# A change to a kernel

A Trainium2 kernel in Tile. Each change is traced through the code before it is run; then its result is given, and at the end why.

## The inputs

From the reference program:

~~~python
D_MODEL = 1024
BATCH = 1
SEQ = 512
DEPTH = 2
MIX_WIDTH = D_MODEL
CONV_WIDTH = MIX_WIDTH // 2
ATT_WIDTH = MIX_WIDTH - CONV_WIDTH
HEAD_DIM = 64
N_ATT_HEADS = ATT_WIDTH // HEAD_DIM
N_CONV_GROUPS = CONV_WIDTH // HEAD_DIM
CONV_K = 3
N_MEM = 256
N_XHEADS = 4
XHEAD_DIM = D_MODEL // N_XHEADS
D_FF = 2816
Q_BLOCK = 128
EPS = 1e-6
IN_COLS = 3 * CONV_WIDTH + 3 * ATT_WIDTH + N_ATT_HEADS
SPLITS = [CONV_WIDTH, 2 * CONV_WIDTH, 3 * CONV_WIDTH,
          3 * CONV_WIDTH + ATT_WIDTH, 3 * CONV_WIDTH + 2 * ATT_WIDTH,
          3 * CONV_WIDTH + 3 * ATT_WIDTH]
kernel_name = "hybrid_conv_fox_macaron_memxattn"
_drawn_inputs = setup_inputs
def setup_inputs(seed: int = 0) -> dict:
    key = jax.random.key(seed)
    ks = jax.random.split(key, 24)
    f32 = jnp.float32
    def w(k, shape, fan_in):
        return jax.random.normal(k, shape, f32) * (fan_in ** -0.5)
    def gain(k, shape):
        return 1.0 + 0.1 * jax.random.normal(k, shape, f32)
    return {
        "x": jax.random.normal(ks[0], (BATCH, SEQ, D_MODEL), f32),
        "mem": jax.random.normal(ks[1], (BATCH, N_MEM, D_MODEL), f32),
        "g_ffn1": gain(ks[2], (DEPTH, D_MODEL)),
        "w_ffn1_gu": w(ks[3], (DEPTH, D_MODEL, 2 * D_FF), D_MODEL),
        "w_ffn1_down": w(ks[4], (DEPTH, D_FF, D_MODEL), D_FF),
        "g_mix": gain(ks[5], (DEPTH, D_MODEL)),
        "w_mix_in": w(ks[6], (DEPTH, D_MODEL, IN_COLS), D_MODEL),
        "w_conv": w(ks[7], (DEPTH, CONV_K, CONV_WIDTH), CONV_K),
        "b_f": 2.0 + 0.5 * jax.random.normal(ks[8], (DEPTH, N_ATT_HEADS), f32),
        "g_conv_out": gain(ks[9], (DEPTH, CONV_WIDTH)),
        "g_att_out": gain(ks[10], (DEPTH, ATT_WIDTH)),
        "w_mix_out": w(ks[11], (DEPTH, MIX_WIDTH, D_MODEL), MIX_WIDTH),
        "g_xattn": gain(ks[12], (DEPTH, D_MODEL)),
        "g_mem": gain(ks[13], (DEPTH, D_MODEL)),
        "w_xq": w(ks[14], (DEPTH, D_MODEL, D_MODEL), D_MODEL),
        "w_xkv": w(ks[15], (DEPTH, D_MODEL, 2 * D_MODEL), D_MODEL),
        "w_xo": w(ks[16], (DEPTH, D_MODEL, D_MODEL), D_MODEL),
        "g_ffn2": gain(ks[17], (DEPTH, D_MODEL)),
        "w_ffn2_gu": w(ks[18], (DEPTH, D_MODEL, 2 * D_FF), D_MODEL),
        "w_ffn2_down": w(ks[19], (DEPTH, D_FF, D_MODEL), D_FF),
        "g_final": gain(ks[20], (D_MODEL,)),
    }
def setup_inputs(seed=0):
    import zlib
    import numpy as np
    out = dict(_drawn_inputs(seed))
    spreads = {}
    factors = {'g_xattn': 5.229, 'g_mem': 3.328}
    for name, (base, spread) in spreads.items():
        noise = np.random.default_rng([zlib.crc32(name.encode()), seed]).standard_normal(out[name].shape)
        drawn = base * np.exp(spread * noise) if base else spread * noise
        out[name] = __import__('jax').numpy.asarray(drawn.astype(out[name].dtype))
    for name, factor in factors.items():
        out[name] = (out[name] * factor).astype(out[name].dtype)
    return out
~~~

## The kernel

This version passes the check below. Parts that the changes do not touch are left out, as marked.

~~~python
from contextlib import ExitStack
import concourse.bass as bass
import concourse.tile as tile
from concourse import mybir
from concourse._compat import with_exitstack
F32 = mybir.dt.float32
F32R = mybir.dt.float32r
AF = mybir.ActivationFunctionType
ALU = mybir.AluOpType
AX = mybir.AxisListType
PSUM = bass.MemoryType.PSUM
P = 128
D = 1024
S = 512
NM = 256
DEPTH = 2
DFF = 2816
KD = D // P
CW = 512
NT = S // P
NH = 8
NXH = 4
EPS = 1e-6
CHUNKS = (256, 512, 512, 512, 512, 512)
C_ID, C_ONE, C_MASK, C_COEF = 0, 128, 256, 768
N_COEF = 12
N_CONST = C_COEF + N_COEF
BIG_BUFS = 12
UNIT_BUFS = 3
AHEAD = 2
T_BUFS = 56
class Weights:
    def __init__(self, nc, big_pool, unit_pool):
        self.nc, self.big_pool, self.unit_pool = nc, big_pool, unit_pool
        self.raws, self.units, self.limits = [], [], []
        self.loaded = self.freed = self.split = self.taken = 0
        self.tiles, self.ready = {}, {}
        self.limit, self.slow = 0, 0
    def big(self, shape, dt=F32):
        return self.big_pool.tile(
            list(shape), dt, name="big", tag="big", padded_shape=[P, 1024 // shape[2] , shape[2]]
        )
    def raw(self, w, k0, nk, *cols):
        limit = self.limit
        if self.slow:
            self.slow -= 1
            limit = min(limit, self.limits[-1])
        self.limits.append(limit)
        self.raws.append((w, k0, nk, cols))
        return len(self.raws) - 1
    def unit(self, r, pre=None, after=None):
        self.units.append((r, pre, after or (lambda: self.free(r))))
    def block(self, w, k0, nk, *cols):
        self.unit(self.raw(w, k0, nk, *cols))
    def quads(self, w, c0, n):
        r, tmp = {}, {}
        def raw(q, h):
            r[q, h] = self.raw(w, 2 * h + (4 if q[0] == "2" else 0), 2, (c0 + (DFF if q[1] == "2" else 0), n))
        def tt(out, a, b, op):
            self.nc.vector.tensor_tensor(out=out, in0=a, in1=b, op=op)
            return out
        def block(q, h):
            return self.tiles[r[q, h]]
        def keep():
            pass
        def t3(h):
            tmp[h] = self.big((P, 2, n))
            return tt(tmp[h], block("22", h), block("12", h), ALU.subtract)
        def t2(h):
            return tt(tmp[h], tmp[h], block("11", h), ALU.add)
        def t1(h):
            return tt(block("11", h), block("12", h), block("11", h), ALU.subtract)
        def t4(h):
            return tt(block("21", h), block("21", h), tmp.pop(h), ALU.subtract)
        def freeing(*qs):
            return lambda: [self.free(r[q]) for q in qs]
        def product(i):
            for h in range(2):
                if i == 1:
                    raw("11", h)
                    self.unit(r["11", h], None, keep)
                elif i == 7:
                    raw("22", h)
                    raw("12", h)
                    self.unit(None, lambda h=h: t3(h), keep)
                elif i == 2:
                    raw("21", h)
                    self.unit(r["21", h], None, keep)
                elif i == 6:
                    self.unit(None, lambda h=h: t2(h), keep)
                elif i == 5:
                    self.unit(None, lambda h=h: t1(h), freeing(("11", h), ("12", h)))
                elif i == 4:
                    self.unit(None, lambda h=h: t4(h), freeing(("21", h)))
                else:
                    self.unit(r["22", h], None, freeing(("22", h)))
        return product
    def free(self, r):
        del self.tiles[r]
        self.freed += 1
        self.load()
    def load(self, most=None):
        while self.loaded < len(self.raws) and self.loaded - self.freed < self.limits[self.loaded]:
            if most is not None and self.loaded >= most:
                break
            w, k0, nk, cols = self.raws[self.loaded]
            t = self.big((P, nk, sum(n for _, n in cols)))
            at = 0
            for c0, n in cols:
                self.nc.sync.dma_start(
                    out=t[:, :, at : at + n],
                    in_=w[k0 * P : (k0 + nk) * P, c0 : c0 + n].rearrange("(k p) c -> p k c", p=P),
                )
                at += n
            self.tiles[self.loaded] = t
            self.loaded += 1
    def prefetch(self, n=AHEAD):
        while self.split < len(self.units) and self.split < self.taken + n:
            r, pre, after = self.units[self.split]
            src = pre() if pre else self.tiles[r]
            hi, lo = (
                self.unit_pool.tile(list(src.shape), F32R, name=e, tag=e, padded_shape=[P, 1024 // src.shape[2], src.shape[2]])
                for e in ("whi", "wlo")
            )
            self.nc.scalar.copy(out=hi, in_=src)
            self.nc.vector.tensor_tensor(out=lo, in0=src, in1=hi.bitcast(F32), op=ALU.subtract)
            self.ready[self.split] = (hi, lo)
            self.split += 1
            after()
    def take(self):
        self.prefetch(1)
        u = self.ready.pop(self.taken)
        self.taken += 1
        self.prefetch()
        return u
@with_exitstack
def trunk(ctx, tc, a, consts, out):
    nc = tc.nc
    cpool = ctx.enter_context(tc.tile_pool(name="cpool", bufs=1))
    big_pool = ctx.enter_context(tc.tile_pool(name="big", bufs=BIG_BUFS))
    unit_pool = ctx.enter_context(tc.tile_pool(name="unit", bufs=UNIT_BUFS))
    tpool = ctx.enter_context(tc.tile_pool(name="t", bufs=T_BUFS))
    spool = ctx.enter_context(tc.tile_pool(name="small", bufs=8))
    pspool = ctx.enter_context(tc.tile_pool(name="ps", bufs=8, space=PSUM))
    def T(dt=F32, shape=(P, 512)):
        return tpool.tile(list(shape), dt, name="t", tag="t")
    def SM(n):
        return spool.tile([P, n], F32, name="s", tag="s", padded_shape=[P, 8])
    def PS():
        return pspool.tile([P, 512], F32, name="ps", tag="ps")
    mm = nc.tensor.matmul
    def mm3(ps, lhs, rhs, first, last):
        pairs = ((lhs[0], rhs[0]), (lhs[0], rhs[1]), (lhs[1], rhs[0]))
        for i, (x, y) in enumerate(pairs):
            mm(ps, x, y, start=first and i == 0, stop=last and i == 2)
    def split(src, shape=(P, 512), n=None):
        hi, lo = T(F32R, shape), T(F32R, shape)
        h, l = (hi, lo) if n is None else (hi[:, :n], lo[:, :n])
        nc.scalar.copy(out=h, in_=src)
        nc.vector.tensor_tensor(out=l, in0=src, in1=h.bitcast(F32), op=ALU.subtract)
        return hi, lo
    def split_scaled(src, col, shape=(P, 512), hi=None, lo=None):
        if hi is None:
            hi, lo = T(F32R, shape), T(F32R, shape)
        nc.scalar.activation(out=hi, in_=src, func=AF.Copy, scale=col)
        nc.vector.scalar_tensor_tensor(
            out=lo, in0=src, scalar=col, in1=hi.bitcast(F32), op0=ALU.mult, op1=ALU.subtract
        )
        return hi, lo
    cst = cpool.tile([P, N_CONST], F32, name="cst")
    nc.sync.dma_start(out=cst[:, :C_MASK], in_=consts[:, :C_MASK])
    ident = cst[:, C_ID : C_ID + P]
    ones = cst[:, C_ONE : C_ONE + P]
    def coef(i, n=1):
        return cst[:, C_COEF + i : C_COEF + i + n]
    names = ("g_ffn1", "g_mix", "g_xattn", "g_mem", "g_ffn2")
    grow = cpool.tile([P, P], F32, name="grow")
    gcol = cpool.tile([P, P], F32, name="gcol")
    grow1 = cpool.tile([16, P], F32, name="grow1")
    nc.scalar.dma_start(out=grow1, in_=a["g_ffn1"].rearrange("l (j p) -> (l j) p", p=P))
    bf_row = cpool.tile([1, DEPTH * NH], F32, name="bf_row")
    def load_small():
        for i, n in enumerate(names):
            if i:
                nc.scalar.dma_start(
                    out=grow[16 * i : 16 * i + 16, :], in_=a[n].rearrange("l (j p) -> (l j) p", p=P)
                )
        nc.scalar.dma_start(out=grow[80:88, :], in_=a["g_final"].rearrange("(j p) -> j p", p=P))
        nc.scalar.dma_start(
            out=grow[88:96, :], in_=a["g_conv_out"].rearrange("l (j p) -> (l j) p", p=P)
        )
        nc.scalar.dma_start(
            out=grow[96:104, :], in_=a["g_att_out"].rearrange("l (j p) -> (l j) p", p=P)
        )
        nc.scalar.dma_start(
            out=grow[104:128, :], in_=a["w_conv"].rearrange("l k (j p) -> (l k j) p", p=P)
        )
        nc.scalar.dma_start(out=bf_row, in_=a["b_f"].rearrange("(o l) h -> o (l h)", o=1))
        nc.scalar.dma_start(out=cst[:, C_MASK:], in_=consts[:, C_MASK:])
    xin = {}
    def load_x(h):
        for u in range(2):
            both = big_pool.tile([P, 2, 512], F32, name="big", tag="big")
            nc.sync.dma_start(
                out=both,
                in_=a["x"][0, u * 256 : (u + 1) * 256, h * 512 : (h + 1) * 512].rearrange(
                    "(t p) c -> p t c", p=P
                ),
            )
            for t in range(2):
                xin[2 * u + t, h] = both[:, t, :]
    load_x(0)
    W = Weights(nc, big_pool, unit_pool)
    for l in range(DEPTH):
        for which in (1, 2):
            gu, dn = a[f"w_ffn{which}_gu"][l], a[f"w_ffn{which}_down"][l]
            if which == 2:
                w_in, w_out = a["w_mix_in"][l], a["w_mix_out"][l]
                W.limit = 4
                for k in range(4):
                    W.block(w_in, 2 * k, 2, (2560, 512))
# ... lines 222 to 227 left out
                for c in range(2):
                    for k in range(4):
                        W.block(a["w_xkv"][l], 2 * k, 2, (D + 512 * c, 512))
                W.limit = BIG_BUFS - 4
                for n in ("w_xq", "w_xo"):
                    for c in range(KD):
                        W.block(a[n][l], 0, KD, (P * c, P))
                W.slow = 10
            W.limit = BIG_BUFS - 2
            product = {}
            for op, c, i in ffn_plan():
                c0 = sum(CHUNKS[:c])
                if op == "plain":
                    W.block(gu, 2 * i, 2, (c0, 256), (DFF + c0, 256))
                elif op == "product":
                    if c not in product:
                        product[c] = W.quads(gu, c0, CHUNKS[c])
                    product[c](i)
                elif op == "down":
                    W.block(dn, c0 // P, CHUNKS[c] // P, (256 * i, 256))
    W.load(2)
    load_x(1)
    W.load()
    gps = PS()
    nc.tensor.transpose(gps[:, :16], grow1, ident[:16, :16])
    nc.vector.tensor_copy(out=gcol[:, :16], in_=gps[:, :16])
    def small():
        ps = PS()
        nc.tensor.transpose(ps[:, :P], grow, ident)
        nc.vector.tensor_copy(out=gcol[:, 16:], in_=ps[:, 16:P])
        for l in range(DEPTH):
            for q in range(8):
                nc.vector.tensor_copy(
                    out=bf_rep[:, l, q], in_=bf_v[:, l, :].unsqueeze(2).broadcast_to([1, NH, 2])
                )
        for l in range(DEPTH):
            mm(
                ps[:, P + l : P + l + 1], bf_rep[:, l].rearrange("o q h d -> o (q h d)"),
                ones[0:1, 0:1], start=True, stop=True,
            )
        nc.vector.tensor_copy(out=bf_col, in_=ps[:, P : P + DEPTH])
    def gain(n, l, j):
        return gcol[:, 16 * names.index(n) + 8 * l + j :][:, :1]
    def col(i):
        return gcol[:, i : i + 1]
    bf_rep = cpool.tile([1, DEPTH, 8, NH, 2], F32, name="bf_rep")
    bf_v = bf_row.rearrange("o (l h) -> o l h", l=DEPTH)
    bf_col = cpool.tile([P, DEPTH], F32, name="bf_col")
    mhalf = cpool.tile([P, NT], F32, name="mhalf")
    nc.vector.memset(mhalf, -0.5)
    class Norm:
        def __init__(self, width):
            self.width, self.acc = width, None
        def add(self, src):
            sq = T()
            nc.scalar.activation(out=sq, in_=src, func=AF.Square)
            if self.acc is None:
                self.acc = sq
            else:
                nc.vector.tensor_add(out=self.acc, in0=self.acc, in1=sq)
        def column(self):
            ps = PS()
            for t in range(NT):
                nc.tensor.transpose(
                    ps[:, t * P : (t + 1) * P], self.acc[:, t * P : (t + 1) * P], ident
                )
            v = SM(NT)
            nc.vector.tensor_reduce(
                out=v, in_=ps.rearrange("p (t f) -> p t f", t=NT), axis=AX.X, op=ALU.add
            )
            nc.vector.tensor_scalar(
                out=v, in0=v, scalar1=1.0 / self.width, scalar2=EPS, op0=ALU.mult, op1=ALU.add
            )
            self.r = SM(NT)
            nc.gpsimd.tensor_tensor(out=self.r, in0=v, in1=mhalf, op=ALU.pow)
            self.acc = None
        def spread(self):
            ps = PS()
            for t in range(NT):
                nc.tensor.transpose(
                    ps[:, t * P : (t + 1) * P], self.r[:, t : t + 1].broadcast_to([P, P]), ident
                )
            self.rb = T()
            nc.scalar.copy(out=self.rb, in_=ps)
    class Normed:
        def __init__(self, g):
            self.g, self.norm, self.h = g, Norm(D), [None] * KD
        def add(self, j):
            self.h[j] = split_scaled(x[j], self.g(j))
            self.norm.add(x[j])
    def normed(n, l):
        return Normed(lambda j: gain(n, l, j))
    def project(ps, w, h, c0=0, ks=None, nk=KD, first=None, last=None, n=512):
        ks = range(nk) if ks is None else ks
        for k in ks:
            mm3(
                ps[:, :n], [u[:, k, c0 : c0 + P] for u in w], [u[:, :n] for u in h[k]],
                first=(k == 0) if first is None else first and k == ks[0],
                last=(k == nk - 1) if last is None else last and k == ks[-1],
            )
    class FfnNormed:
        def __init__(self, g):
            self.g, self.norm = g, Norm(D)
            self.f, self.h, self.s, self.made = {}, {}, {}, {}
        def add(self, j):
            f = self.f[j] = T()
            nc.scalar.activation(out=f, in_=x[j], func=AF.Copy, scale=self.g(j))
            self.h[j] = split(f)
            self.norm.add(x[j])
        def part(self, i, k):
            if i in (1, 2, 4):
                half = slice(256, 512) if i == 4 else slice(0, 256)
                return [e[:, half] for e in self.h[k if i == 1 else k + 4]]
            return [e[:, k % 2, :] for e in self.made[i, k // 2]]
        def prepare(self, i):
            for k in range(4):
                a, b = self.f[k], self.f.get(k + 4)
                if i == 7:
                    s = self.s[k] = T()
                    o = s[:, :256]
                    nc.vector.tensor_sub(out=o, in0=a[:, :256], in1=a[:, 256:])
                elif i == 6:
                    s = self.s[k]
                    o = s[:, 256:]
                    nc.vector.tensor_add(out=s[:, :256], in0=a[:, 256:], in1=b[:, 256:])
                    nc.vector.tensor_sub(out=o, in0=s[:, :256], in1=a[:, :256])
                elif i == 5:
                    o = self.s[k][:, :256]
                else:
                    o = self.s.pop(k)[:, 256:]
                    nc.vector.tensor_sub(out=o, in0=b[:, :256], in1=o)
                    del self.f[k], self.f[k + 4]
                if k % 2 == 0:
                    self.made[i, k // 2] = T(F32R, (P, 2, 256)), T(F32R, (P, 2, 256))
                hi, lo = self.part(i, k)
                nc.scalar.copy(out=hi, in_=o)
                nc.vector.tensor_tensor(out=lo, in0=o, in1=hi.bitcast(F32), op=ALU.subtract)
    def ffn_normed(n, l):
        return FfnNormed(lambda j: gain(n, l, j))
    def swiglu_half(n, after, early=None):
        s, act, turned, banks = {}, {}, {}, []
        def product(c, i):
            m = CHUNKS[c]
            bank = [PS()[:, :m] for _ in range(2)]
            for h in range(2):
                w = W.take()
                for k in range(2):
                    for e in range(2):
                        mm3(
                            bank[e], [z[:, e * P : (e + 1) * P] for z in n.part(i, 2 * h + k)],
                            [z[:, k, :] for z in w], h == k == 0, h == k == 1,
                        )
            if c == 1 and i == 1:
                n.prepare(3)
            r = n.norm.r
            for e in range(2):
                ps = bank[e]
                if i in (1, 7):
                    s[i, e] = T()[:, :m]
                    nc.scalar.copy(out=s[i, e], in_=ps)
                elif i == 2:
                    act[c, e] = g = T()[:, :m]
                    nc.vector.tensor_add(out=g, in0=ps, in1=s[1, e])
                    nc.scalar.activation(out=g, in_=g, func=AF.Silu, scale=r[:, e : e + 1])
                elif i == 6:
                    v = s[1, e]
                    nc.vector.tensor_add(out=v, in0=ps, in1=v)
                    nc.vector.tensor_add(out=s[7, e], in0=v, in1=s[7, e])
                elif i == 5:
                    s[5, e] = T()[:, :m]
                    nc.vector.tensor_add(out=s[5, e], in0=ps, in1=s[7, e])
                    nc.vector.tensor_add(out=s[1, e], in0=ps, in1=s[1, e])
                elif i == 4:
                    act[c, 2 + e] = g = s.pop((7, e))
                    nc.vector.tensor_add(out=g, in0=ps, in1=g)
                    nc.scalar.activation(out=g, in_=g, func=AF.Silu, scale=r[:, 2 + e : 3 + e])
                    nc.vector.scalar_tensor_tensor(
                        out=g, in0=s.pop((5, e)), scalar=r[:, 2 + e : 3 + e], in1=g,
                        op0=ALU.mult, op1=ALU.mult,
                    )
                else:
                    v, g = s.pop((1, e)), act[c, e]
                    nc.vector.tensor_add(out=v, in0=ps, in1=v)
                    nc.vector.scalar_tensor_tensor(
                        out=g, in0=v, scalar=r[:, e : e + 1], in1=g, op0=ALU.mult, op1=ALU.mult
                    )
        def plain(i):
            if not i:
                banks.extend(PS() for _ in range(NT))
            w = W.take()
            if early and i == 1:
                early()
            for k in range(2):
                for t in range(NT):
                    mm3(
                        banks[t], [z[:, t * P : (t + 1) * P] for z in n.h[2 * i + k]],
                        [z[:, k, :] for z in w], i == k == 0, i == 3 and k == 1,
                    )
            if i == 2:
                n.norm.column()
            if i:
                n.prepare({1: 7, 2: 6, 3: 5}[i])
            if i == 3:
                r = n.norm.r
                for t in range(NT):
                    act[0, t] = g = T()[:, :256]
                    nc.scalar.activation(out=g, in_=banks[t][:, :256], func=AF.Silu, scale=r[:, t : t + 1])
                    nc.vector.scalar_tensor_tensor(
                        out=g, in0=banks[t][:, 256:], scalar=r[:, t : t + 1], in1=g,
                        op0=ALU.mult, op1=ALU.mult,
                    )
                banks.clear()
        def turn(c):
            g = [act.pop((c, t)) for t in range(NT)]
            turned[c] = []
            for f in range(CHUNKS[c] // P):
                ps = PS()
                for t in range(NT):
                    nc.tensor.transpose(ps[:, t * P : (t + 1) * P], g[t][:, f * P : (f + 1) * P], ident)
                turned[c].append(split(ps))
        def down(c, i):
            nk = CHUNKS[c] // P
            w = W.take()
            for e in range(2):
                j = 2 * i + e
                ps = PS()
                project(ps, w, turned[c], c0=e * P, nk=nk)
                nc.vector.scalar_tensor_tensor(
                    out=x[j], in0=ps, scalar=0.5, in1=x[j], op0=ALU.mult, op1=ALU.add
                )
                if c == len(CHUNKS) - 1:
                    after.add(j)
            if i == 3:
                del turned[c]
        for op, c, i in ffn_plan():
            if op == "plain":
                plain(i)
            elif op == "product":
                product(c, i)
            elif op == "turn":
                turn(c)
                if early and c == 2:
                    small()
            else:
                down(c, i)
        n.h.clear()
        n.made.clear()
    class Conv:
        def __init__(self, l, n):
            self.l, self.n, self.norm, self.y = l, n, Norm(CW), []
            self.rb2 = T()
            nc.scalar.activation(out=self.rb2, in_=n.norm.rb, func=AF.Square)
        def step(self, kind, i):
            ps = PS()
            project(ps, W.take(), self.n.h)
            t = T()
            if kind == "zc":
# ... lines 485 to 487 left out
            if kind == "zb":
                nc.vector.tensor_mul(out=t, in0=ps, in1=self.n.norm.rb)
                nc.vector.tensor_mul(out=t, in0=t, in1=self.u)
                self.norm.add(t)
                self.y.append(t)
                return
            nc.vector.tensor_mul(out=t, in0=ps, in1=self.c)
            self.u = o = T()
            tap = [col(104 + 12 * self.l + 4 * k + i) for k in range(3)]
            nc.scalar.activation(out=o, in_=t, func=AF.Copy, scale=tap[2])
            for s, w in ((1, tap[1]), (2, tap[0])):
                nc.vector.scalar_tensor_tensor(
                    out=o[:, s:], in0=t[:, : 512 - s], scalar=w, in1=o[:, s:], op0=ALU.mult, op1=ALU.add
                )
    def scaled(y, norm, base):
        for i, t in enumerate(y):
            nc.vector.scalar_tensor_tensor(
                out=t, in0=t, scalar=col(base + i), in1=norm.rb, op0=ALU.mult, op1=ALU.mult
            )
            yield split(t)
    def forget_bias(l, n, ps, q):
        z, ab = T(), T()
        nc.vector.tensor_mul(out=z, in0=ps, in1=n.norm.rb)
        bf = bf_col[:, l : l + 1]
        nc.vector.tensor_scalar(out=z, in0=z, scalar1=bf, scalar2=None, op0=ALU.add)
        nc.vector.scalar_tensor_tensor(out=ab, in0=z, scalar=-1.0, in1=z, op0=ALU.mult, op1=ALU.min)
        nc.vector.tensor_scalar(out=z, in0=z, scalar1=0.0, scalar2=None, op0=ALU.min)
        nc.scalar.activation(out=ab, in_=ab, func=AF.Exp)
        nc.scalar.activation(out=ab, in_=ab, func=AF.Ln, bias=1.0)
        nc.vector.tensor_sub(out=z, in0=z, in1=ab)
        c = T()
        nc.vector.memset(ab, 1.0)
        nc.vector.tensor_tensor_scan(out=c, data0=ab, data1=z, initial=0.0, op0=ALU.mult, op1=ALU.add)
        hi = T(F32R)
        nc.scalar.copy(out=hi, in_=c)
# ... lines 523 to 536 left out
    def by_size(a, b, c):
        return [a[:, :P], b[:, : 2 * P], a[:, P:], c]
    def pair():
        both = W.big((P, 2, 512), F32R)
        return both[:, 0, :], both[:, 1, :]
    def mixer(l, n, after):
        wf_raw = spool.tile([P, KD, NH], F32, name="wf_raw", tag="wf_raw", bufs=1)
# ... lines 544 to 557 left out
        wf2 = spool.tile([P, KD, NH, 2], F32, name="wf2", tag="wf2", bufs=1)
        nc.vector.tensor_copy(out=wf2, in_=wf_raw.unsqueeze(3).broadcast_to([P, KD, NH, 2]))
        wf = [unit_pool.tile([P, KD, P], F32R, name=f"w{e}", tag=f"w{e}") for e in ("hi", "lo")]
        rep = wf2.rearrange("p k h d -> p k (h d)").unsqueeze(2).broadcast_to([P, KD, 8, 16])
        w4 = [e.rearrange("p k (q c) -> p k q c", q=8) for e in wf]
        nc.scalar.copy(out=w4[0], in_=rep)
# ... lines 564 to 579 left out
        norm = Norm(CW)
# ... lines 581 to 610 left out
        def scores(h):
# ... lines 612 to 632 left out
            wsm[h] = w
        def turn(h):
            w = wsm.pop(h)
            his, los, pss = ([f() for _ in range(3)] for f in (lambda: T(F32R), lambda: T(F32R), PS))
            for kt, ps in enumerate(by_size(*pss)[::-1]):
                for t in range(kt, NT):
                    nc.tensor.transpose(
                        ps[:, (t - kt) * P : (t - kt + 1) * P],
                        w[t][:, kt * P : (kt + 1) * P], ident,
                    )
            for i, m in ((2, 512), (1, 256), (0, 512)):
                hi, lo, ps = his[i][:, :m], los[i][:, :m], pss[i][:, :m]
                nc.scalar.copy(out=hi, in_=ps)
                nc.vector.tensor_tensor(out=lo, in0=ps, in1=hi.bitcast(F32), op=ALU.subtract)
            wt[h] = list(zip(by_size(*his)[::-1], by_size(*los)[::-1]))
# ... lines 648 to 665 left out
        def job(n):
            for _ in range(n):
                kind, i = jobs.pop(0)
                (head_rows if kind in "qk" else conv.step)(kind, i)
# ... lines 670 to 703 left out
    def memory_load():
        for t in range(2):
            for h in range(2):
                mem_in[t, h] = T()
                nc.sync.dma_start(
                    out=mem_in[t, h], in_=a["mem"][0, t * P : (t + 1) * P, h * 512 : (h + 1) * 512]
                )
# ... lines 711 to 761 left out
    def memory_values(m):
# ... lines 763 to 776 left out
        return v
    def cross_attention(l, n, kT, v, after):
        q = [None] * KD
        o = [None] * KD
# ... lines 781 to 798 left out
        def scores(h):
# ... lines 800 to 824 left out
            for tt in range(2):
                nc.gpsimd.tensor_tensor(
                    out=out[tt], in0=out[tt],
                    in1=inv[:, 2 * tt : 2 * tt + 2].unsqueeze(2).broadcast_to([P, 2, NM]), op=ALU.mult,
                )
            return out
        def turn(w):
            out = []
            for mt in range(2):
                ps = PS()
                for t in range(NT):
                    nc.tensor.transpose(
                        ps[:, t * P : (t + 1) * P], w[t // 2][:, t % 2, mt * P : (mt + 1) * P], ident
                    )
                out.append(split(ps))
            return out
        def weigh(h, w):
            for d in range(2):
                c0 = (h % 2) * 256 + d * P
                ps = PS()
                for mt in range(2):
                    mm3(ps, [e[:, c0 : c0 + P] for e in v[mt][h // 2]], w[mt], mt == 0, mt == 1)
                o[2 * h + d] = split(ps)
        ws, wt = {}, {}
        for h in range(NXH):
            query(2 * h)
            if h >= 2:
                weigh(h - 2, wt.pop(h - 2))
            if h >= 1:
                ws[h - 1] = scores(h - 1)
            query(2 * h + 1)
            if h >= 1:
                wt[h - 1] = turn(ws.pop(h - 1))
        n.h = None
        ws[3] = scores(3)
        weigh(2, wt.pop(2))
        pss = [PS() for _ in range(2)]
        ww = [W.take() for _ in range(2)]
        project(pss[0], ww[0], o, ks=range(0, 6), first=True, last=False)
        wt[3] = turn(ws.pop(3))
        project(pss[1], ww[1], o, ks=range(0, 6), first=True, last=False)
        weigh(3, wt.pop(3))
        def done(j, ps):
            nc.vector.tensor_add(out=x[j], in0=ps, in1=x[j])
            after.add(j)
        ps2, w2 = PS(), W.take()
        project(ps2, w2, o, ks=range(0, 6), first=True, last=False)
        for i in range(2):
            project(pss[i], ww[i], o, ks=range(6, 8), first=False, last=True)
            done(i, pss[i])
        project(ps2, w2, o, ks=range(6, 8), first=False, last=True)
        done(2, ps2)
        for j in range(3, KD):
            ps = PS()
            project(ps, W.take(), o)
            done(j, ps)
    class Final:
        def __init__(self):
            self.norm = Norm(D)
            self.out = [T() for _ in range(2 * NT)]
            self.held = []
        def add(self, j):
            self.norm.add(x[j])
            xg = T()
            nc.scalar.activation(out=xg, in_=x[j], func=AF.Copy, scale=col(80 + j))
            self.turn()
            self.held.append((j, xg))
        def turn(self):
            if not self.held:
                return
            j, xg = self.held.pop()
            ps = PS()
            for t in range(NT):
                nc.tensor.transpose(ps[:, t * P : (t + 1) * P], xg[:, t * P : (t + 1) * P], ident)
            for t in range(NT):
                dst = self.out[2 * t + j // 4][:, (j % 4) * P : (j % 4 + 1) * P]
                if t % 2:
                    nc.vector.tensor_copy(out=dst, in_=ps[:, t * P : (t + 1) * P])
                else:
                    nc.scalar.copy(out=dst, in_=ps[:, t * P : (t + 1) * P])
        def finish(self):
            self.norm.column()
            self.turn()
            for t in range(NT):
                for h in range(2):
                    o = self.out[2 * t + h]
                    r = self.norm.r[:, t : t + 1]
                    if h:
                        nc.vector.tensor_scalar(out=o, in0=o, scalar1=r, scalar2=None, op0=ALU.mult)
                    else:
                        nc.scalar.activation(out=o, in_=o, func=AF.Copy, scale=r)
                    nc.sync.dma_start(
                        out=out[0, t * P : (t + 1) * P, h * 512 : (h + 1) * 512], in_=o
                    )
    x = [cpool.tile([P, 512], F32, name=f"x{j}") for j in range(KD)]
    n = ffn_normed("g_ffn1", 0)
    def bring(js):
        for j in js:
            ps = PS()
            for t in range(NT):
                nc.tensor.transpose(
                    ps[:, t * P : (t + 1) * P], xin[t, j // 4][:, (j % 4) * P : (j % 4 + 1) * P], ident
                )
            nc.vector.tensor_copy(out=x[j], in_=ps)
            n.add(j)
    def second():
        bring(range(4, KD))
        xin.clear()
        load_small()
    nc.vector.memset(grow, 0.0)
    bring(range(4))
    W.prefetch()
    early = second
    final = None
    for l in range(DEPTH):
        n2 = normed("g_mix", l)
        swiglu_half(n, n2, early)
        early = None
        n3 = normed("g_xattn", l)
        kv = mixer(l, n2, n3)
        n4 = ffn_normed("g_ffn2", l)
        cross_attention(l, n3, *kv, n4)
        if l == DEPTH - 1:
            n = final = Final()
        else:
            n = ffn_normed("g_ffn1", l + 1)
        swiglu_half(n4, n)
    final.finish()
MIX_COL = {"q": 1536, "k": 2048, "zc": 512, "zv": 1024, "zb": 0}
_CONV = [(n, i) for i in range(4) for n in ("zc", "zv", "zb")]
_HEADS = [[("q", p), ("k", p)] for p in range(4)]
MIX = (
    _HEADS[0] + _CONV[:4] + _HEADS[1] + _CONV[4:6] + _HEADS[2] + _CONV[6:8] + _HEADS[3] + _CONV[8:]
)
MIX_FIRST = 5
MIX_STEP = [1, 3, 1, 3, 1, 3, 1, 1, 1, 0]
def ffn_plan():
    out, last = [("plain", 0, i) for i in range(4)], len(CHUNKS) - 1
    for c in range(1, len(CHUNKS)):
        d = [("down", c - 1, i) for i in range(4)]
        p = {i: ("product", c, i) for i in range(1, 8)}
        t = ("turn", c - 1, 0)
        out += [p[1], t, p[7], d[0], p[2], d[1], p[6], d[2], p[5], p[4], p[3], d[3]]
    out += [("turn", last, 0)] + [("down", last, i) for i in range(4)]
    return out
_INS = [
    "x", "mem", "g_ffn1", "w_ffn1_gu", "w_ffn1_down", "g_mix", "w_mix_in", "w_conv", "b_f",
    "g_conv_out", "g_att_out", "w_mix_out", "g_xattn", "g_mem", "w_xq", "w_xkv", "w_xo",
    "g_ffn2", "w_ffn2_gu", "w_ffn2_down", "g_final",
]
def _constants():
# ... lines 976 to 979 left out
    c[:, C_ONE : C_ONE + P] = 1.0
    c[:, C_MASK + 384 : C_MASK + 512] = np.where(i[None, :] > i[:, None], -3.0e38, 0.0)
    odd, block, head = i % 2, (i // 16) % 4, (i % 16) // 2
    k = C_COEF
# ... lines 984 to 992 left out
def kernel(**inputs):
    import numpy as np
    import concourse.bacc as bacc
    from concourse.bass_utils import run_bass_kernel_spmd
    nc = bacc.Bacc("TRN2", target_bir_lowering=False, num_devices=1)
    arrays, aps = {}, {}
    for name in _INS:
        v = np.ascontiguousarray(inputs[name])
        arrays[f"in_{name}"] = v
        aps[name] = nc.dram_tensor(
            f"in_{name}", v.shape, mybir.dt.from_np(v.dtype), kind="ExternalInput"
        ).ap()
    arrays["in_consts"] = _constants()
    consts = nc.dram_tensor("in_consts", (P, N_CONST), F32, kind="ExternalInput").ap()
    out = nc.dram_tensor("out_0", (1, S, D), F32, kind="ExternalOutput").ap()
# ... lines 1008 to 1012 left out
~~~

## The check

Each version is built for the chip and then run in the instruction-level simulator with its race detector on. The run must end, and the outputs must be finite and agree with the reference within bounds. A version can fail by a data race, a semaphore race, a deadlock, NaN or inf, wrong values, a read of memory that it has not written, or a refusal by the build. The simulator fills memory that was never written with NaN and refuses most reads of bytes that still belong to an earlier tile. Tile gives a tile its slot at its first write; tiles of one tag take their slots in the order in which the code first writes them, while other ready work may be reordered; a deadlock over slots is found when the kernel is built.

## Change 1, to the kernel above

~~~diff
--- before.py
+++ after.py
@@ -48,8 +48,8 @@
         self.limits.append(limit)
         self.raws.append((w, k0, nk, cols))
         return len(self.raws) - 1
-    def unit(self, r, pre=None, after=None):
-        self.units.append((r, pre, after or (lambda: self.free(r))))
+    def unit(self, r, pre=None, after=None, keep=False):
+        self.units.append((r, pre, after or (lambda: self.free(r)), keep))
     def block(self, w, k0, nk, *cols):
         self.unit(self.raw(w, k0, nk, *cols))
     def quads(self, w, c0, n):
@@ -116,12 +116,16 @@
             self.loaded += 1
     def prefetch(self, n=AHEAD):
         while self.split < len(self.units) and self.split < self.taken + n:
-            r, pre, after = self.units[self.split]
+            r, pre, after, keep = self.units[self.split]
             src = pre() if pre else self.tiles[r]
-            hi, lo = (
-                self.unit_pool.tile(list(src.shape), F32R, name=e, tag=e, padded_shape=[P, 1024 // src.shape[2], src.shape[2]])
-                for e in ("whi", "wlo")
-            )
+            if keep:
+                hi, lo = (self.big(src.shape, F32R) for _ in range(2))
+            else:
+                k, n = src.shape[1:]
+                hi, lo = (
+                    self.unit_pool.tile([P, k, n], F32R, name=e, tag=e, padded_shape=[P, 1024 // n, n])
+                    for e in ("whi", "wlo")
+                )
             self.nc.scalar.copy(out=hi, in_=src)
             self.nc.vector.tensor_tensor(out=lo, in0=src, in1=hi.bitcast(F32), op=ALU.subtract)
             self.ready[self.split] = (hi, lo)
@@ -173,6 +177,9 @@
     ones = cst[:, C_ONE : C_ONE + P]
     def coef(i, n=1):
         return cst[:, C_COEF + i : C_COEF + i + n]
+    warm = cpool.tile([1, 1], F32, name="warm")
+    nc.vector.memset(warm, 0.0)
+    nc.scalar.activation(out=warm, in_=warm, func=AF.Silu)
     names = ("g_ffn1", "g_mix", "g_xattn", "g_mem", "g_ffn2")
     grow = cpool.tile([P, P], F32, name="grow")
     gcol = cpool.tile([P, P], F32, name="gcol")
@@ -182,21 +189,20 @@
     def load_small():
         for i, n in enumerate(names):
             if i:
-                nc.scalar.dma_start(
+                nc.sync.dma_start(
                     out=grow[16 * i : 16 * i + 16, :], in_=a[n].rearrange("l (j p) -> (l j) p", p=P)
                 )
-        nc.scalar.dma_start(out=grow[80:88, :], in_=a["g_final"].rearrange("(j p) -> j p", p=P))
-        nc.scalar.dma_start(
+        nc.sync.dma_start(
             out=grow[88:96, :], in_=a["g_conv_out"].rearrange("l (j p) -> (l j) p", p=P)
         )
-        nc.scalar.dma_start(
+        nc.sync.dma_start(
             out=grow[96:104, :], in_=a["g_att_out"].rearrange("l (j p) -> (l j) p", p=P)
         )
-        nc.scalar.dma_start(
+        nc.sync.dma_start(
             out=grow[104:128, :], in_=a["w_conv"].rearrange("l k (j p) -> (l k j) p", p=P)
         )
-        nc.scalar.dma_start(out=bf_row, in_=a["b_f"].rearrange("(o l) h -> o (l h)", o=1))
-        nc.scalar.dma_start(out=cst[:, C_MASK:], in_=consts[:, C_MASK:])
+        nc.sync.dma_start(out=bf_row, in_=a["b_f"].rearrange("(o l) h -> o (l h)", o=1))
+        nc.sync.dma_start(out=cst[:, C_MASK:], in_=consts[:, C_MASK:])
     xin = {}
     def load_x(h):
         for u in range(2):
@@ -243,11 +249,15 @@
                     if c not in product:
                         product[c] = W.quads(gu, c0, CHUNKS[c])
                     product[c](i)
+                elif op == "down" and l == DEPTH - 1 and which == 2 and c == len(CHUNKS) - 1:
+                    W.limit = 4
+                    W.unit(W.raw(dn, c0 // P + 2 * (i % 2), 2, (512 * (i // 2), 512)), keep=True)
                 elif op == "down":
                     W.block(dn, c0 // P, CHUNKS[c] // P, (256 * i, 256))
     W.load(2)
     load_x(1)
     W.load()
+    load_small()
     gps = PS()
     nc.tensor.transpose(gps[:, :16], grow1, ident[:16, :16])
     nc.vector.tensor_copy(out=gcol[:, :16], in_=gps[:, :16])
@@ -364,7 +374,7 @@
                 nc.vector.tensor_tensor(out=lo, in0=o, in1=hi.bitcast(F32), op=ALU.subtract)
     def ffn_normed(n, l):
         return FfnNormed(lambda j: gain(n, l, j))
-    def swiglu_half(n, after, early=None):
+    def swiglu_half(n, after=None, early=None):
         s, act, turned, banks = {}, {}, {}, []
         def product(c, i):
             m = CHUNKS[c]
@@ -459,7 +469,52 @@
                     after.add(j)
             if i == 3:
                 del turned[c]
+        def leave(c):
+            xs = {}
+            for h in range(2):
+                for t in range(NT):
+                    ps = PS()
+                    for j in range(4):
+                        nc.tensor.transpose(
+                            ps[:, j * P : (j + 1) * P], x[4 * h + j][:, t * P : (t + 1) * P], ident
+                        )
+                    xs[t, h] = T()
+                    nc.scalar.copy(out=xs[t, h], in_=ps)
+            turn(c)
+            w = [W.take() for _ in range(4)]
+            for t in range(NT):
+                ss, v, r = SM(2), SM(1), SM(1)
+                for h in range(2):
+                    ps, o = PS(), xs[t, h]
+                    for k in range(4):
+                        mm3(
+                            ps, [e[:, t * P : (t + 1) * P] for e in turned[c][k]],
+                            [e[:, k % 2, :] for e in w[2 * h + k // 2]], k == 0, k == 3,
+                        )
+                    nc.vector.scalar_tensor_tensor(
+                        out=o, in0=ps, scalar=0.5, in1=o, op0=ALU.mult, op1=ALU.add
+                    )
+                    sq = T()
+                    nc.scalar.activation(out=sq, in_=o, func=AF.Square, accum_out=ss[:, h : h + 1])
+                nc.vector.tensor_add(out=v, in0=ss[:, 0:1], in1=ss[:, 1:2])
+                nc.vector.tensor_scalar(
+                    out=v, in0=v, scalar1=1.0 / D, scalar2=EPS, op0=ALU.mult, op1=ALU.add
+                )
+                nc.gpsimd.tensor_tensor(out=r, in0=v, in1=mhalf[:, 0:1], op=ALU.pow)
+                for h in range(2):
+                    o = xs.pop((t, h))
+                    nc.vector.scalar_tensor_tensor(
+                        out=o, in0=o, scalar=r, in1=gfin[:, h * 512 : (h + 1) * 512],
+                        op0=ALU.mult, op1=ALU.mult,
+                    )
+                    nc.sync.dma_start(
+                        out=out[0, t * P : (t + 1) * P, h * 512 : (h + 1) * 512], in_=o
+                    )
         for op, c, i in ffn_plan():
+            if after is None and c == len(CHUNKS) - 1 and op != "product":
+                if op == "turn":
+                    leave(c)
+                continue
             if op == "plain":
                 plain(i)
             elif op == "product":
@@ -878,44 +933,6 @@
             ps = PS()
             project(ps, W.take(), o)
             done(j, ps)
-    class Final:
-        def __init__(self):
-            self.norm = Norm(D)
-            self.out = [T() for _ in range(2 * NT)]
-            self.held = []
-        def add(self, j):
-            self.norm.add(x[j])
-            xg = T()
-            nc.scalar.activation(out=xg, in_=x[j], func=AF.Copy, scale=col(80 + j))
-            self.turn()
-            self.held.append((j, xg))
-        def turn(self):
-            if not self.held:
-                return
-            j, xg = self.held.pop()
-            ps = PS()
-            for t in range(NT):
-                nc.tensor.transpose(ps[:, t * P : (t + 1) * P], xg[:, t * P : (t + 1) * P], ident)
-            for t in range(NT):
-                dst = self.out[2 * t + j // 4][:, (j % 4) * P : (j % 4 + 1) * P]
-                if t % 2:
-                    nc.vector.tensor_copy(out=dst, in_=ps[:, t * P : (t + 1) * P])
-                else:
-                    nc.scalar.copy(out=dst, in_=ps[:, t * P : (t + 1) * P])
-        def finish(self):
-            self.norm.column()
-            self.turn()
-            for t in range(NT):
-                for h in range(2):
-                    o = self.out[2 * t + h]
-                    r = self.norm.r[:, t : t + 1]
-                    if h:
-                        nc.vector.tensor_scalar(out=o, in0=o, scalar1=r, scalar2=None, op0=ALU.mult)
-                    else:
-                        nc.scalar.activation(out=o, in_=o, func=AF.Copy, scale=r)
-                    nc.sync.dma_start(
-                        out=out[0, t * P : (t + 1) * P, h * 512 : (h + 1) * 512], in_=o
-                    )
     x = [cpool.tile([P, 512], F32, name=f"x{j}") for j in range(KD)]
     n = ffn_normed("g_ffn1", 0)
     def bring(js):
@@ -930,12 +947,10 @@
     def second():
         bring(range(4, KD))
         xin.clear()
-        load_small()
     nc.vector.memset(grow, 0.0)
     bring(range(4))
     W.prefetch()
     early = second
-    final = None
     for l in range(DEPTH):
         n2 = normed("g_mix", l)
         swiglu_half(n, n2, early)
@@ -945,11 +960,14 @@
         n4 = ffn_normed("g_ffn2", l)
         cross_attention(l, n3, *kv, n4)
         if l == DEPTH - 1:
-            n = final = Final()
+            gfin = W.big((P, 1, D))[:, 0, :]
+            nc.sync.dma_start(
+                out=gfin, in_=a["g_final"].rearrange("(o d) -> o d", o=1).broadcast_to([P, D])
+            )
+            swiglu_half(n4)
         else:
             n = ffn_normed("g_ffn1", l + 1)
-        swiglu_half(n4, n)
-    final.finish()
+            swiglu_half(n4, n)
 MIX_COL = {"q": 1536, "k": 2048, "zc": 512, "zv": 1024, "zb": 0}
 _CONV = [(n, i) for i in range(4) for n in ("zc", "zv", "zb")]
 _HEADS = [[("q", p), ("k", p)] for p in range(4)]
~~~

### Trace

1. Diff, in order.
 - `unit` gains `keep`, and the unit tuple becomes four long.
 - `prefetch` unpacks four values. A keep unit takes two tiles of tag "big". Any other unit executes `k, n = src.shape[1:]` and takes "whi"/"wlo" of `unit_pool`.
 - `warm` is a [1,1] tile in `cpool`.
 - `load_small` moves to the sync queue and drops `g_final`. Its call moves from `second` to just after `W.load()`.
 - The last four down raws become [P,2,512] with limit 4.
 - `leave` replaces `Final` and uses tags t, ps and s, plus `gfin` in tag big.

2. `unit`: every append goes through `self.units.append((r, pre, after or ..., keep))`, and the only unpacking takes four names. `quads` passes three positional arguments, so `keep=False` holds there. The local function `keep()` in `quads` is passed as `after`, not as the flag. This closes.

3. `prefetch(self, n=AHEAD)`: can the new local `n` disturb the loop? The condition is `self.split < self.taken + n`, read on every trip. The body now assigns `n` from the shape, in the same function scope. First call, `W.prefetch()` after `bring(range(4))`: taken 0, split 0, n 2. Unit 0 is plain block 0, shape [P,2,512], so n becomes 512. Split becomes 1, and 1 < 0+512. The loop does not stop at 2 as before.

4. How far does it run? One FFN has 4 plain units, 5 chunks of 7 products times 2 halves (70), and 6 chunks of 4 downs (24): 98 units. Product units have last dimension 512 and downs 256. At the last one, split 98 < 256, so it goes on. The mixer follows with four blocks of (2560, 512), units 98 to 101, n 512. Lines 222 to 227 are left out. The users show `project(ps, W.take(), self.n.h)`, which indexes eight k with P columns, so a unit is [P,8,128] and n is 128. With n = 128 the loop ends once split reaches 128. A wider unit there would only prolong it. So at least 128 units are split in one call.

5. Does Python stop first with a missing key in `self.tiles[r]`? Loading depends on `loaded`, `freed` and `limits`; `limits` is fixed when the raws are listed, and after the first loads `loaded` and `freed` are driven by `after()` in unit order, which is the same order as before. `taken` does not enter `load`. On the printed lines no key is missing. The call completes and emits 128 pairs of first writes.

6. Is that many first writes harmful with UNIT_BUFS = 3? The write of unit 3's "whi" waits for the readers of unit 0, which are matmuls emitted later in code. Other ready work may be reordered, so those matmuls can go ahead. Within the FFN this alone is no proven cycle: unit m waits for the use of unit m-3, which needs no later weight.

7. Another user of the tag is the mixer: `wf = [unit_pool.tile([P, KD, P], F32R, name=f"w{e}", tag=f"w{e}") ...]`, first written by `nc.scalar.copy(out=w4[0], in_=rep)`. When the mixer starts, taken is 98 and split is 128. `take` calls `prefetch(1)` and then `prefetch()` with n 2, and 128 < 100 is false, so nothing was added during the FFN. `wf` is therefore the 129th "whi" tile, after units 0 to 127. Three slots mean it needs unit 125 released.

8. Who releases unit 125? `MIX` has 8 head jobs and 12 conv jobs: 20 units. With the four value blocks, 98+4+20 = 122. The w_xkv key blocks follow; eight of P columns, by the analogous use, are units 122 to 129. Unit 125 is then a key projection of the memory. It contracts the normed memory, and its `ps` tile is first written in code after those of the attention. The attention scores use the forget bias, whose projection uses `wf`. So `wf` waits for the reader of unit 125, that reader's `ps` tile waits behind those of attention, and attention waits for `wf`. In the old code split was at most two past taken, so `wf` stood right behind units already near use. The exact block layout and the bodies of `scores` and `mixer` are partly left out, but the start of `forget_bias` and the tag of `wf` are printed. The cycle is one of slots, which the build looks for.

9. `warm`: the vector memset writes [1,1] before the Silu reads it in place on ScalarE. The tile is SBUF fp32, and Tile orders the pair. Closed.

10. `load_small` is now called right after `W.load()`, while `nc.vector.memset(grow, 0.0)` still stands before `bring(range(4))`. Who writes `grow` last before `small()` transposes it? The DMAs write rows 16:80 and 88:128. The memset then covers all 128 rows, ordered behind them as write after write. Before the change the memset came first, because `second` ran later. So `gcol[:, 16:]` becomes zero: `g_mix`, `g_xattn`, `g_mem`, `g_ffn2`, the second FFN's `g_ffn1` at columns 8 to 15 excepted, both output gains and the conv taps. Columns 0 to 15 come from `grow1` and survive. This gives finite wrong results if the kernel runs at all. `bf_row` and the mask are not overwritten.

11. Norms over zero vectors: `column` adds EPS before `pow` with -0.5, so no infinity follows there.

12. `leave`: `turned[c]` holds four splits, because CHUNKS[5] = 512. For h = 0 the weights are w[0], w[1], raws c0//P+0 and +2 with columns 0 to 511. For h = 1 they are w[2], w[3] with columns 512 to 1023. `w[2 * h + k // 2]` with `k % 2` matches. Each matmul writes 512 fp32 columns, one bank. `ss` columns are each written by `accum_out` before the add. GpSimd works on SBUF `v` and `mhalf`. Operands are legal.

13. Big tag at the tail: keep pairs take 8 tiles, `gfin` one, and limit 4 leaves up to four raws. 8+1+4 = 13 against 12 slots, but raws are freed on splitting, so the thirteenth can wait for a split. No cycle is shown here. `gfin` is filled by DMA before its read.

14. Weighing: the overwritten `n` makes the first prefetch run to 128 units, placing `wf` behind weights whose use depends on `wf`. That would be found at build, before any value exists. The wiped `grow` is certain on every schedule, but it needs a run to show. The uncertainty is in the hidden unit layout; should the slots untie, wrong values follow. The forecast is a deadlock over the slots of "whi", with wrong values as the second candidate.

Verdict before the run: it deadlocks (chance of passing: 2 in 100).

### Result

The version deadlocked.

~~~text
DeadlockException: Deadlock detected!
Tile wf2_12900 (needed by I-12901, InstTensorCopy from kernel.py::614) is waiting for a slot of tag 'wf2' (without tag= or offset=, a tile's tag is its name) of pool 'small' (bufs=1); all of that tag's slots are held by wf2_3286.
Tile whi_807 (needed by I-809, InstTensorCopy from kernel.py::129) is waiting for a slot of tag 'whi' (without tag= or offset=, a tile's tag is its name) of pool 'unit' (bufs=3); all of that tag's slots are held by whi_789, whi_795, whi_801.
Tile big_859 (needed by I-860, InstDMACopy from kernel.py::110) is waiting for a slot of tag 'big' (without tag= or offset=, a tile's tag is its name) of pool 'big' (bufs=12); all of that tag's slots are held by big_787, big_793, big_799, big_805, big_811, big_817, big_823, big_829, big_835, big_841, big_847, big_853.
If the tiles on a line above must be live at the same time, raise bufs= for their tag or give some of them another tag.
  line 1026, in kernel: with tile.TileContext(nc) as tc:
~~~

## Trying a fix

Step 3 found it: `k, n = src.shape[1:]` overwrites the look-ahead bound, so `whi_789`, `whi_795` and `whi_801` hold all three slots, `whi_807` waits, and layer 0's `wf2_3286` stays held behind the queued splits. Step 10's late memset of `grow` needs mending too.

~~~diff
--- before.py
+++ after.py
@@ -122,7 +122,7 @@
                 hi, lo = (self.big(src.shape, F32R) for _ in range(2))
             else:
-                k, n = src.shape[1:]
+                k, m = src.shape[1:]
                 hi, lo = (
-                    self.unit_pool.tile([P, k, n], F32R, name=e, tag=e, padded_shape=[P, 1024 // n, n])
+                    self.unit_pool.tile([P, k, m], F32R, name=e, tag=e, padded_shape=[P, 1024 // m, m])
                     for e in ("whi", "wlo")
                 )
@@ -258,4 +258,5 @@
     load_x(1)
     W.load()
+    nc.vector.memset(grow, 0.0)
     load_small()
     gps = PS()
@@ -948,5 +949,4 @@
         bring(range(4, KD))
         xin.clear()
-    nc.vector.memset(grow, 0.0)
     bring(range(4))
     W.prefetch()
~~~

With `m` for the width, `prefetch` stops at two units ahead again, so `wf` follows units near their use. Zeroing `grow` first keeps the loaded gains and still defines rows 0 to 15 and 80 to 87. The remaining risk is `gfin`: ten raws, two `t3` tiles and `gfin` make 13 for 12 big slots. `t2(0)` and `t1(0)` need no new slot and can run early, releasing a "12" block, so a pass is likely. Chance of passing: 82 in 100.

The patched version passed the check.

The pass confirms that the look-ahead bound was the fault, and the patch cures it without extra order; the patched version was not run on a chip. Nothing of the change is given up: `gfin` stays in tag "big", and the forecast's peak of 13 tiles on 12 slots did not deadlock. No run tested the moved memset alone, so that hunk is not proven. The printed lines show no other place to mend.

## Why change 1 failed

The rule comes from the code's scoping and the stated slot order: a parameter that a loop condition rereads is the loop's bound, and tiles of one tag are first written in code order, so every split added by run-ahead stands before a later tile of its tag. Before the change `prefetch` kept the shape in `src.shape` and never assigned `n`, so at most `AHEAD` units stood ahead of `taken`.

Why the loop closes is not printed whole: the readers of the held units come behind `wf`, likely through attention or through `ps` tiles written in code order, and `mixer` is partly left out.

The memset of `grow` is a separate fault of values: of two writes to the same rows, the later in program order stays.

On a chip. The build stops while the instructions are being ordered, so no program exists and nothing reaches a chip.

The trace in hindsight. Step 3 decided it: `1 < 0+512`. Step 4's 98 units for one FFN hold, and steps 7 and 8 rightly put `wf` behind the units of the run-ahead.

Step 8's dependence on unit 125 follows from step 7's count, but the message does not show the cycle closing there. From `whi_807` to the unit before `big_859` there are nine units; if the call ends at split 128, as step 7 assumed, `whi_807` is at most unit 119 and the holders at most 118. The jam then sits before unit 125. Steps 4, 7 and 8 rested on left-out unit shapes and block layout.

Step 13 counted the "big" slots only at the tail and missed the peak inside the last FFN: ten raws, two `tmp` tiles and `gfin` on twelve slots. The patched version keeps all of these in that tag and passes. The second `t3` can wait, because `t2(0)` and `t1(0)` write in place, need no "whi" slot, and so can release a "12" block first.

Step 10's wiped `grow` was never run by itself; recounted, it holds, and the patched version puts the memset ahead of the loads.

To carry over. When an edit adds a local name inside a loop, check that the loop's condition does not reread that name. If it bounds look-ahead over a tag with few slots, find which later tile of the same tag the run-ahead pushes back.
